# A change to a kernel

A Trainium2 kernel in raw Bass. Each change is traced through the code before it is run; then its result is given, and at the end why.

## The inputs

From the reference program:

~~~python
D_MODEL = 1024
BATCH = 1
SEQ = 256
DEPTH = 2
N_MIXERS = 2
N_META = 16
N_HEADS = 16
QK_NOPE_DIM = 64
QK_ROPE_DIM = 32
QK_HEAD_DIM = QK_NOPE_DIM + QK_ROPE_DIM
V_HEAD_DIM = 64
Q_LORA_RANK = 384
KV_LORA_RANK = 256
ROPE_THETA = 10000.0
Q_BLOCK = 128
POOL_WINDOWS = (2, 4, 8, 16)
N_POOL_GROUPS = len(POOL_WINDOWS)
POOL_GROUP_DIM = D_MODEL // N_POOL_GROUPS
D_FF = 2816
CONV_WIDTH = 3
NORM_EPS = 1e-6
N_MLA_LAYERS = len(range(0, DEPTH, N_MIXERS))
N_POOL_LAYERS = DEPTH - N_MLA_LAYERS
DEPTH_2 = 1
GLA_HEADS = 4
GLA_DK = 64
GLA_DV = 128
GLA_QK_DIM = GLA_HEADS * GLA_DK
GLA_V_DIM = GLA_HEADS * GLA_DV
GATE_RANK = 16
GATE_NORMALIZER = 16.0
CHUNK = 64
CONV_DIM = 512
IN_SPLITS = (GLA_QK_DIM, GLA_QK_DIM, GLA_V_DIM, GLA_V_DIM, GATE_RANK, CONV_DIM, CONV_DIM, CONV_DIM)
IN_DIM = sum(IN_SPLITS)
MIX_DIM = GLA_V_DIM + CONV_DIM
FFN_HIDDEN = int(math.ceil(8 * D_MODEL / 3 / 256) * 256)
PLE_DIM = 256
_drawn_inputs = setup_inputs
def setup_inputs(seed=0):
    out = dict(first_inputs(seed))
    for name, value in second_inputs(seed + 1).items():
        if name != "x":
            out[name + "_2"] = value
    return out
def setup_inputs(seed=0):
    import zlib
    import numpy as np
    out = dict(_drawn_inputs(seed))
    spreads = {}
    factors = {'ffn_conv_b': 4.541, 'b_gate_2': 7.221, 'gn_g_2': 7.096, 'ln2_g_2': 3.187, 'ln3_g_2': 8.0}
    for name, (base, spread) in spreads.items():
        noise = np.random.default_rng([zlib.crc32(name.encode()), seed]).standard_normal(out[name].shape)
        drawn = base * np.exp(spread * noise) if base else spread * noise
        out[name] = __import__('jax').numpy.asarray(drawn.astype(out[name].dtype))
    for name, factor in factors.items():
        out[name] = (out[name] * factor).astype(out[name].dtype)
    return out
~~~

## The kernel

This version passes the check below. Parts that the changes do not touch are left out, as marked.

~~~python
from contextlib import ExitStack
import numpy as np
import concourse.bass as bass
from concourse import mybir
F32 = mybir.dt.float32
F32R = mybir.dt.float32r
I32 = mybir.dt.int32
ALU = mybir.AluOpType
ACT = mybir.ActivationFunctionType
AX = mybir.AxisListType.X
LOOPED = ("e", "fpost0", "fpost1")
P = 128
D = 1024
DC = D // P
META, SEQ = 16, 256
T1 = META + SEQ
# ... lines 17 to 19 left out
NH, NOPE, ROPE, VD = 16, 64, 32, 64
QR, KVR = 384, 256
QC, KC = QR // P, KVR // P
# ... lines 23 to 29 left out
EPS = 1e-6
WINDOWS = (2, 4, 8, 16)
GH, GDK, GDV = 4, 64, 128
FAR, DIAGONAL = 7, 8
LEVEL_ORDER = [DIAGONAL] + list(range(8))
FIRST_LEVEL = LEVEL_ORDER[0]
LEVEL_BEFORE = {b: a for a, b in zip(LEVEL_ORDER, LEVEL_ORDER[1:])}
# ... lines 37 to 43 stand in the diff
    for name, n in names:
        PCOLS[name] = at
        at += n
    return at
NPAR = _place([("mix_pre0", 8), ("mix_pre1", 8), ("mix_post0", 8), ("mix_post1", 8),
# ... lines 49 to 52 left out
               ("b_gate", 2), ("conv2", 12), ("gn", 1)])
# ... lines 54 to 67 left out
FIRST_UNIT, FIRST_BLOCK, UNITS, BLOCKS = {}, {}, [], []
# ... lines 69 to 77 left out
for _i, _x in enumerate(BLOCKS):
# ... lines 79 to 81 left out
class Steps:
    def __init__(self, engine, sem, marks):
        self.engine, self.sem, self.marks = engine, sem, marks
# ... lines 85 to 92 left out
    def step(self, name=None):
        self.n += 1
        if name is not None:
            self.marks[name] = (self.engine, self.n, self.label if self.i is not None else None)
        return self.sem, 1
    def now(self):
        return self.sem, self.n if self.i is None else self.i * self.stride + self.n
def program(nc, dram, marks, final):
    ctx = ExitStack()
    with ctx:
        def sb(name, shape, dt=F32, stack=None):
            return (stack or ctx).enter_context(nc.sbuf_tensor(name, shape, dt))
# ... lines 105 to 107 left out
        def done(name, i=None):
            engine, n, loop = marks.get(name, ("scalar", 1, None))
            stride = marks.get(("stride", engine, loop), 1)
            if final and name not in marks:
                raise KeyError(name)
            if isinstance(i, tuple):
                i, n = i[0], n - i[1] * stride
            return step_sems[engine], n if i is None else i * stride + n
# ... lines 116 to 129 left out
        ident = sb("ident", [P, P])
        ones = sb("ones", [P, P])
        h = sb("h", [P, DC, T1])
        m = sb("m", [P, DC, T1])
        uh = sb("u_high", [P, DC, T1], F32R)
        ul = sb("u_low", [P, DC, T1], F32R)
# ... lines 136 to 149 stand in the diff
        mla = ExitStack()
        Q = sb("q_heads", [96, NH, T1], stack=mla)
        K = sb("k_heads", [96, NH, T1], stack=mla)
        V = sb("v_tokens", [96, 3, D], stack=mla)
# ... lines 154 to 171 left out
        pz = sb("pool_z", [P, 3, D], stack=pl)
# ... lines 173 to 178 left out
        eq = sb("gla_exp_pre", [P, 512])
        ek = sb("gla_exp_suf", [P, 512])
# ... lines 181 to 188 left out
        bank = [ctx.enter_context(nc.psum_tensor(f"bank{b}", [P, 512], F32)) for b in range(8)]
# ... lines 190 to 198 left out
        def _(sp):
            sp.dma_start(par[:, 0:DC], dram["par"][:, 0:DC]).then_inc(gains_in, 16)
            for p, cols in enumerate(first_pieces()):
# ... lines 202 to 208 left out
            for name, units, tiles, _, _ in STREAM:
                n0, cols, src = FIRST_UNIT[name], tiles * P, dram["w_" + name]
                if units < 8:
                    for u in range(units):
# ... lines 213 to 218 left out
                        if n == 1:
                            for dst, src_ in ((ident[:, :], dram["ident"]), (par[:, DC:NPAR], dram["par"][:, DC:NPAR]),
# ... lines 221 to 258 left out
        def _(pe):
# ... lines 260 to 276 left out
            def unit(n, T, xs, chunk_ready=None, middle=None, i=None, order=None):
                U = UNITS[n]
# ... lines 279 to 283 left out
                for at, k in enumerate(order or range(kc)):
# ... lines 285 to 288 left out
                    for b in range(nb):
                        hi, lo = weights(n, k * nb + b)
                        last = three(bank[BLOCKS[U["first"] + b]["bank"]][:, 0:T], hi, lo,
                                     xs[0][:, k, 0:T], xs[1][:, k, 0:T], at == 0, at == kc - 1)
                        if at == kc - 1:
                            last.then_inc(products, 1)
            def blocks_in_turn(n, T, operands, kc):
                U = UNITS[n]
                parts_ready(n)
                for b in range(U["blocks"]):
                    bank_free(U["first"] + b)
                    for k in range(kc):
                        hi, lo = weights(n, k * U["blocks"] + b)
                        rhi, rlo = operands(b, k)
# ... lines 303 to 322 stand in the diff
            def u_ready(name):
                def wait(c):
                    i, k = (c // 2, c % 2) if name == "e" and c < DC - 2 else (None, c)
# ... lines 326 to 328 left out
            def squares(a, n):
                return [acc[:, a, i * P:(i + 1) * P] for i in range(-(-n // P))]
            def ffn_up(l, T, sums_name):
# ... lines 332 to 334 left out
                norm_sums(sums_name, f"{sums_name} acc {DC - 2}", squares(0, T), True)
# ... lines 336 to 352 left out
            def piece_ready(k):
# ... lines 354 to 359 left out
                u_ready("a0")(k)
            unit(n, T1, (uh, ul), piece_ready)
# ... lines 362 to 368 stand in the diff
            for name in ("uqn", "uqr"):
                blocks_in_turn(FIRST_UNIT[name], T1, lambda b, k: (uh[:, k, :], ul[:, k, :]), QC)
# ... lines 371 to 375 left out
            for half in range(2):
                for t, (q0, nq) in enumerate(QT):
# ... lines 378 to 380 left out
                    for k in range(KC):
                        at = slice(k * D + half * 512, k * D + half * 512 + 512)
# ... lines 383 to 385 left out
                        last = nc.tensor.matmul(out, ul[:, QC + k, toks], wh[n % 2][:, at],
                                                start=False, stop=k == KC - 1)
                    last.then_inc(products, 1)
# ... lines 389 to 391 left out
            for s in range(-1, NH + 2):
                if s + 1 < NH:
# ... lines 394 to 397 left out
                    for out, (q0, nq) in ((X[0:96, 0:96], QT[0]), (X[0:96, 96:288], QT[1]), (Y[0:80, 0:T1], QT[2])):
                        last = nc.tensor.matmul(out, Q[:, g, q0:q0 + nq], K[:, g, 0:q0 + nq], start=True, stop=True)
                    last.then_inc(*S.step(f"scores {g}"))
                if s >= 2:
# ... lines 402 to 408 left out
                    for c, (k0, nk) in enumerate(QT):
                        last = nc.tensor.matmul(o[:, k0:T1], V[0:nk, c, g * VD:(g + 1) * VD],
                                                PT[0:nk, g % 2, PTOFF[c]:PTOFF[c] + T1 - k0],
                                                start=c == 0, stop=c == 2)
                    last.then_inc(*S.step(f"values {g}"))
                if 1 <= s <= NH:
# ... lines 415 to 420 left out
                    for out, t, c in ((bank[4][0:96, 0:96], 0, 0), (bank[4][0:96, 96:192], 1, 0),
# ... lines 422 to 425 left out
                        last = nc.tensor.transpose(out, src, ident[0:nq, 0:nq])
                    last.then_inc(*S.step(f"transposes {g}"))
# ... lines 428 to 433 left out
            norm_sums("post0", f"post0 acc {DC - 2}", squares(0, T1), True)
# ... lines 435 to 437 left out
            norm_sums("fpost0", f"fpost0 acc {DC - 2}", squares(0, T1), True)
# ... lines 439 to 442 left out
            for half in range(2):
                for t, (t0, nt_) in enumerate(TT):
                    b = first + half * len(TT) + t
                    bank_free(b)
                    for g in range(2 * half, 2 * half + 2):
                        out = bank[BLOCKS[b]["bank"]][0:nt_, (g % 2) * 256:(g % 2) * 256 + 256]
                        for k in range(2):
                            if t == 0:
                                u_ready("a1")(2 * g + k)
# ... lines 452 to 454 left out
                            last = nc.tensor.matmul(out, ul[:, 2 * g + k, toks], wh[n % 2][:, at],
                                                    start=False, stop=k == 1)
                    last.then_inc(products, 1)
                if half == 0:
                    norm_sums("a1", f"a1 acc {DC - 2}", squares(0, T1), True)
            pe.wait_ge(tables_in, 80)
            for c in range(DC):
# ... lines 462 to 465 left out
                for t, (t0, nt_) in enumerate(TT):
                    last = nc.tensor.matmul(bank[BLOCKS[b]["bank"]][:, t0:T1], pz[0:nt_, t, c * P:(c + 1) * P],
                                            wm[0:nt_, g, WIN_AT[t]:WIN_AT[t] + T1 - t0],
                                            start=t == 0, stop=t == len(TT) - 1)
                last.then_inc(products, 1)
            norm_sums("post1", f"post1 acc {DC - 2}", squares(0, T1), True)
# ... lines 472 to 474 left out
            norm_sums("fpost1", f"fpost1 acc {DC - 2}", squares(0, SEQ), True)
            norm_rows("fpost1", token_rows(R_BANK, SEQ))
            def level(l):
# ... lines 478 to 485 left out
                for half in range(2):
                    part = slice(64 * half, 64 * half + 64)
                    for pair in range(2):
                        for i in range(2):
# ... lines 490 to 493 left out
                            last = nc.tensor.matmul(bank[6 + half][:, o:o + P],
# ... lines 495 to 497 left out
                last.then_inc(*S.step(f"level {l} scores"))
# ... lines 499 to 502 left out
            norm_sums("g", f"g acc {DC - 2}", squares(0, T), True)
# ... lines 504 to 506 left out
            for pair in range(2):
                last = nc.tensor.matmul(bank[6][:, pair * SEQ:(pair + 1) * SEQ], wgu[:, pair * P:(pair + 1) * P],
                                        glr[0:16, :], start=True, stop=True)
            last.then_inc(*S.step("gate logits"))
            for v in range(2):
                n = FIRST_UNIT["gin_v"] + v
                parts_ready(n)
                for t in range(2):
# ... lines 515 to 517 left out
                    for k in range(DC):
# ... lines 519 to 521 left out
                        last = nc.tensor.matmul(out, ul[:, k, toks], wh[n % 2][:, at], start=False, stop=k == DC - 1)
                    last.then_inc(products, 1)
            def gla_out():
                pe.wait_ge(*done(f"level {LEVEL_ORDER[8]} kept 1"))
                pe.wait_ge(freed["a"], BLOCKS[FIRST_BLOCK["gin_v"] + 3]["freed"])
                for head in range(GH):
# ... lines 528 to 533 left out
                                     start=True, stop=False)
                    last = nc.tensor.matmul(o[:, at + P:at + 2 * P], gv[:, 1, ch],
                                            Sd[:, half, (pair * 2 + 1) * P:(pair * 2 + 2) * P], start=False, stop=True)
# ... lines 537 to 543 stand in the diff
            unit(FIRST_UNIT["gin_g"], T, us)
            level(LEVEL_ORDER[1])
            unit(FIRST_UNIT["gin_g"] + 1, T, us, None, lambda: level(LEVEL_ORDER[2]))
# ... lines 547 to 570 left out
            norm_sums("e", f"e acc {DC - 2}", squares(0, T), True)
# ... lines 572 to 574 left out
            norm_sums("out", f"out acc {DC - 2}", squares(0, T), True)
            norm_rows("out", token_rows(R_BANK, T))
        @block.scalar
        def _(act):
# ... lines 579 to 594 left out
            def square(name, c, src, T, sem_and_1, k=None, i=None):
# ... lines 596 to 603 left out
                nc.scalar.activation(sq[:, (c if k is None else k) % 2, 0:T], src, ACT.Square).then_inc(*sem_and_1)
            def u_high(name, c, T, t0, gain, k=None, i=None):
# ... lines 606 to 610 left out
                square(name, c, h[:, c, t0:t0 + T], T, S.step(f"{name} sq {label}"), k, i)
            def post(name, c, n, b, gain, k=None, i=None, stride=0, scale=None):
                T = SEQ if name == "fpost1" else T1
                src = bank[BLOCKS[b]["bank"]][:, 0:T]
                if scale is not None:
# ... lines 616 to 618 left out
                    nc.scalar.activation(sq[:, c % 2, 0:T1], src, ACT.Square, scale=scale)\
                        .then_inc(*S.step(f"{name} sq {c}"))
                else:
                    block_done(b, i, stride)
                    square(name, c, src, T, S.step(f"{name} sq {c if k is None else k}"), k, i)
                nc.scalar.activation(m[:, c, 0:T], src, ACT.Copy,
                                     scale=gain if scale is not None else pcol(gain, c)).then_inc(freed["a"], 1)
            def ffn_up(l, T, conv, skip=0):
# ... lines 627 to 631 left out
                def turn(j, place, before):
                    k, i = place
                    n = n0 + (j if i is None else 2 + int(k[1]))
                    U = UNITS[n]
# ... lines 636 to 658 left out
                nc.scalar.activation(warm[:, :], ident[:, 0:1], ACT.Silu).then_inc(*S.step())
# ... lines 660 to 674 left out
            nc.scalar.activation(warm[:, :], ones[:, 0:1], ACT.Copy).then_inc(*S.step())
            act.wait_ge(gains_in, 16)
            for p, cols in enumerate(first_pieces()):
# ... lines 678 to 685 left out
                for c in range(2 * p, 2 * p + 2):
                    u_high("a0", c, T1, 0, "mix_pre0")
# ... lines 688 to 691 left out
            for j in range(QC + KC):
# ... lines 693 to 696 left out
                nc.scalar.activation(sq[:, j % 2, 0:T1], m[:, j, :], ACT.Square).then_inc(*S.step(f"latent sq {j}"))
# ... lines 698 to 704 left out
            nc.scalar.activation(K[64:96, :, :], kr[64:96, :].unsqueeze(1).to_broadcast([32, NH, T1]), ACT.Copy)\
# ... lines 706 to 751 left out
            for c in range(DC):
                act.wait_ge(*done(f"a1 h {c}"))
                u_high("a1", c, T1, 0, "mix_pre1")
            act.wait_ge(*done("a1 1/rms"))
            for half in range(2):
                for t, (t0, nt_) in enumerate(TT):
                    b = FIRST_BLOCK["pool"] + half * len(TT) + t
                    block_done(b)
                    nc.scalar.activation(pz[0:nt_, t, half * 512:(half + 1) * 512], bank[BLOCKS[b]["bank"]][0:nt_, :],
                                         ACT.Copy, scale=nr[0:nt_, t:t + 1]).then_inc(freed["a"], 1)
# ... lines 762 to 779 left out
            nc.scalar.activation(ek[:, :], eq[:, :], ACT.Exp).then_inc(*S.step())
            act.wait_ge(*S.now())
            nc.scalar.activation(ek[:, :], ek[:, :], ACT.Ln, bias=1.0).then_inc(*S.step("gate log"))
            for v in range(2):
                for t in range(2):
                    b = FIRST_BLOCK["gin_v"] + 2 * v + t
                    block_done(b)
                    act.wait_ge(*done("g 1/rms"))
                    nc.scalar.activation(gv[:, t, v * 256:(v + 1) * 256], bank[BLOCKS[b]["bank"]][:, 0:256],
                                         ACT.Copy, scale=nr[:, t:t + 1]).then_inc(freed["a"], 1)
                high(n + 4 + v)
            def level_exps(l):
                B = 1 << l
                v = lambda t, side: t[:, :].rearrange("p (n s b) -> p n s b", s=2, b=B)[:, :, side, :]
                act.wait_ge(*done(f"level {l} sums"))
                nc.scalar.activation(v(eq, 1), v(pre, 1), ACT.Exp).then_inc(*S.step(f"level {l} exp q"))
                nc.scalar.activation(v(ek, 0), v(suf, 0), ACT.Exp).then_inc(*S.step(f"level {l} exp k"))
# ... lines 797 to 820 left out
            for pair in range(2):
# ... lines 822 to 824 left out
                step = S.step("gla out squares")
                nc.scalar.activation((eq, ek)[pair][:, :], src, ACT.Square).then_inc(*step)
# ... lines 827 to 865 left out
            for u in range(4):
# ... lines 867 to 873 left out
                for c in range(2 * u, 2 * u + 2):
                    act.wait_ge(*done(f"out h {c}"))
                    square("out", c, h[:, c, META:T1], T, S.step(f"out sq {c}"))
        @block.vector
        def _(dve):
# ... lines 879 to 893 left out
            def u_low(name, c, T, t0, gain, k=None, i=None):
                label = c if k is None else k
                dve.wait_ge(*done(f"{name} u high {label}", i))
# ... lines 897 to 945 stand in the diff
                dve.wait_ge(*S.now())
            def scaled(out, b, sem_and_1, T, i=None, stride=0):
                block_done(b, i, stride)
                nc.vector.tensor_tensor(out, bank[BLOCKS[b]["bank"]][:, 0:T], rows[:, 0:T], ALU.mult)\
                    .then_inc(*sem_and_1)
            def freed_wait(b, i=None):
# ... lines 952 to 958 stand in the diff
                    nc.vector.tensor_tensor(m[:, c, 0:Tm], m[:, c, 0:Tm], bank[R_BANK][:, 0:Tm], ALU.mult)\
                        .then_inc(*S.step(f"{name} normed {c}"))
                scale(0)
                for c in range(DC + 1):
                    if c == 1:
                        u_low(nxt, 0, T, t0, gain)
                    if c < DC:
                        dve.wait_ge(*done(f"{name} normed {c}"))
                        nc.vector.tensor_tensor(h[:, c, T1 - Tm:T1], h[:, c, T1 - Tm:T1], m[:, c, 0:Tm], ALU.add)\
                            .then_inc(*S.step(f"{nxt} h {c}"))
                    if c + 1 < DC:
                        scale(c + 1)
                    if c > 1:
# ... lines 972 to 978 stand in the diff
                    k, i = place
                    dve.wait_ge(*done(f"silu {l} {of[0]}", of[1]))
                    dve.wait_ge(*S.now())
                    value = cv[:, 1, 0:T] if conv else ur[:, 1, 2:2 + T]
                    nc.vector.tensor_tensor(xf[:, 0:T], cv[:, 0, 0:T], value, ALU.mult)\
# ... lines 984 to 989 left out
                def turn(j, place, before):
# ... lines 991 to 993 left out
                    dve.wait_ge(*S.now())
                    scaled(ur[:, 0, 2:2 + T_in], b, (freed["v"], 1), T_in, i, 4)
                    scaled(ur[:, 1, 2:2 + T_in], b + 1, (freed["v"], 1), T_in, i, 4)
                    if conv:
# ... lines 998 to 1001 left out
                        for tap in (1, 0):
                            for hf in range(2):
                                if tap == 1:
                                    dve.wait_ge(*done(f"tap 2 {l} {hf} {k}", i))
                                elif hf == 0:
                                    dve.wait_ge(*S.now())
                                nc.vector.scalar_tensor_tensor(
                                    cv[:, hf, 0:T], ur[:, hf, skip + tap:skip + tap + T], pcol(f"cw{l}", (tap * 2 + hf) * FC + j),
                                    cv[:, hf, 0:T], ALU.mult, ALU.add).then_inc(*S.step(f"taps {l} {hf} {k}"))
# ... lines 1011 to 1025 left out
            def ffn_down_lows(l):
                n0 = FIRST_UNIT[f"down{l}"]
                with dve.Fori(0, (DC - 2) // 2) as i:
                    for k in range(2):
# ... lines 1030 to 1035 stand in the diff
            nc.vector.memset(sq[:, :, :], 0.0).then_inc(*S.step())
            nc.vector.memset(acc[:, :, :], 0.0).then_inc(*S.step("constants"))
            for p, cols in enumerate(first_pieces()):
# ... lines 1039 to 1041 left out
                    nc.vector.tensor_tensor(wl[0][:, cols], raw[0][:, cols], wh[0][:, cols].bitcast(F32),
                                            ALU.subtract).then_inc(*signal)
                for c in range(2 * p, 2 * p + 2):
# ... lines 1045 to 1051 stand in the diff
                .then_inc(*S.step("pool gains"))
            for hf in range(2):
# ... lines 1054 to 1060 stand in the diff
                if j < QC + KC:
                    r = bank[R_BANK][:, 0:T1] if j < QC else bank[NORM_BANK][:, P:P + T1]
                    nc.vector.tensor_tensor(m[:, j, :], m[:, j, :], r, ALU.mult).then_inc(*S.step(f"latent {j}"))
                if j >= 1:
# ... lines 1065 to 1067 left out
                    nc.vector.scalar_tensor_tensor(ul[:, c, :], m[:, c, :], g, uh[:, c, :].bitcast(F32),
                                                   ALU.mult, ALU.subtract).then_inc(*S.step(f"c u low {c}"))
            b = FIRST_BLOCK["dkr"]
            dve.wait_ge(*S.now())
            for hf, dst in ((0, kr), (1, rb)):
                block_done(b + hf)
                nc.vector.tensor_tensor(dst[:, :], bank[BLOCKS[b + hf]["bank"]][:, 0:T1], ropeR[:, hf, :], ALU.mult)\
                    .then_inc(freed["v"], 1)
            freed_wait(b + 1)
            nc.vector.tensor_tensor(kr[:, :], kr[:, :], rb[:, :], ALU.add).then_inc(*S.step("k rope full"))
            low(4)
            low(5)
            for q4 in range(4):
                b = FIRST_BLOCK["uqr"] + 2 * q4
                for hf, dst in ((0, ra), (1, rb)):
                    block_done(b + hf)
                    if hf == 0:
                        dve.wait_ge(*S.now())
                    nc.vector.tensor_tensor(dst[:, :], bank[BLOCKS[b + hf]["bank"]][:, 0:T1], rope[:, hf, :], ALU.mult)\
                        .then_inc(freed["v"], 1)
                freed_wait(b + 1)
                for j in range(4):
                    part = slice(32 * j, 32 * j + 32)
                    nc.vector.tensor_tensor(Q[64:96, 4 * q4 + j, :], ra[part, :], rb[part, :], ALU.add)\
                        .then_inc(*S.step())
            low(6)
            for half in range(2):
                for t, (q0, nq) in enumerate(QT):
# ... lines 1096 to 1099 left out
                    nc.vector.tensor_copy(V[0:nq, t, half * 512:(half + 1) * 512], bank[BLOCKS[b]["bank"]][0:nq, :])\
                        .then_inc(freed["v"], 1)
            for s in range(NH + 4):
                if s == 3:
                    low(FIRST_UNIT["wo"] + 1)
                if s < NH:
# ... lines 1106 to 1108 left out
                    nc.vector.tensor_tensor(dv, dv, cmask[:, :].unsqueeze(1).to_broadcast([96, 2, 96]), ALU.add)\
                        .then_inc(*S.step())
                    nc.vector.tensor_tensor(Y[0:80, 192:T1], Y[0:80, 192:T1], cmask[0:80, 0:80], ALU.add)\
                        .then_inc(*S.step())
                    dve.wait_ge(*S.now())
                    for t, src in enumerate((X[0:96, 0:96], X[0:96, 96:288], Y[0:80, 0:T1])):
                        nc.vector.reduce_max(mx[0:QT[t][1], p, t:t + 1], src, AX).then_inc(*S.step())
                    dve.wait_ge(*S.now())
                    nc.vector.tensor_scalar(nb[:, p, :], mx[:, p, :], -SCALE, None, ALU.mult)\
# ... lines 1118 to 1126 left out
                if 1 <= s <= NH:
# ... lines 1128 to 1130 left out
                    dve.wait_ge(*S.now())
                    for t, w in enumerate((96, 192, T1)):
                        nq, at = QT[t][1], (0, 96, 288)[t]
                        step = S.step(f"probs {g}")
                        nc.vector.tensor_scalar(Pp[0:nq, p, at:at + w], Pp[0:nq, p, at:at + w], rc[0:nq, p, t:t + 1],
                                                None, ALU.mult).then_inc(*step)
# ... lines 1137 to 1141 left out
            for u in range(3):
                low(FIRST_UNIT["wo"] + u + 2)
            add_post("post0", "f0", "ffn_pre0", T1, 0, FIRST_UNIT["wo"] + 5)
# ... lines 1145 to 1157 stand in the diff
            for pair in range(2):
                block_done(b + 1 + pair)
                nc.vector.scalar_tensor_tensor(gq[:, pair * T:(pair + 1) * T], bank[BLOCKS[b + 1 + pair]["bank"]][:, 0:T],
                                               float(GDK) ** -0.5, rows[:, 0:T], ALU.mult, ALU.mult)\
# ... lines 1162 to 1167 left out
            for pair in range(2):
                nc.vector.tensor_scalar(pre[:, pair * T:(pair + 1) * T], bank[6][:, pair * T:(pair + 1) * T],
                                        pcol("b_gate", pair), None, ALU.add).then_inc(*S.step())
            dve.wait_ge(*S.now())
            nc.vector.scalar_tensor_tensor(eq[:, :], pre[:, :], -1.0, pre[:, :], ALU.mult, ALU.min)\
# ... lines 1173 to 1177 left out
            nc.vector.scalar_tensor_tensor(pre[:, :], pre[:, :], 0.0, ek[:, :], ALU.min, ALU.subtract)\
                .then_inc(*S.step())
            dve.wait_ge(*S.now())
            nc.vector.tensor_scalar(pre[:, :], pre[:, :], 1.0 / 16.0, None, ALU.mult).then_inc(*S.step("level 0 sums"))
            for v in range(2):
                low(n + 4 + v)
            def level_operands(l):
# ... lines 1185 to 1189 left out
                nc.vector.tensor_tensor(v(ql, 1), v(gq, 1), v(eq, 1), ALU.mult).then_inc(*S.step(f"level {l} q"))
                dve.wait_ge(*done(f"level {l} exp k"))
                nc.vector.tensor_tensor(v(kl, 0), v(gk, 0), v(ek, 0), ALU.mult).then_inc(*S.step(f"level {l} k"))
                if l < FAR:
                    nb_ = 2 * SEQ // (2 * B)
                    total = lambda side: v(pre, side)[:, :, B - 1:B].to_broadcast([P, nb_, B])
                    nc.vector.tensor_tensor(v(suf, 0), v(suf, 0), total(1), ALU.add).then_inc(*S.step())
                    dve.wait_ge(*S.now())
                    nc.vector.tensor_tensor(v(pre, 1), v(pre, 1), total(0), ALU.add)\
                        .then_inc(*S.step(f"level {l + 1} sums"))
            def level_kept(l):
                dve.wait_ge(*done(f"level {l} scores"))
                if l == DIAGONAL:
                    dve.wait_ge(*S.now())
                    dve.wait_ge(tables_in, 16 * 7)
                for half in range(2):
                    if l == FAR:
                        nc.vector.tensor_copy(S01[:, half, :], bank[6 + half][:, 0:2 * P]).then_inc(*S.step(f"level {l} kept {half}"))
                    else:
                        mask = lmask[:, min(l, 7), :].unsqueeze(1).to_broadcast([P, 4, P])
# ... lines 1210 to 1212 left out
                dve.wait_ge(*S.now())
            def conv_in(j):
# ... lines 1215 to 1219 left out
                nc.vector.tensor_tensor(ur[:, 0, 2:2 + T], ur[:, 0, 2:2 + T], ur[:, 1, 2:2 + T], ALU.mult)\
                    .then_inc(*S.step(f"conv in {j}"))
            def conv_y(j):
                dve.wait_ge(*done(f"conv tap 2 {j}"))
                for tap in (1, 0):
                    nc.vector.scalar_tensor_tensor(cv[:, 0, 0:T], ur[:, 0, tap:tap + T], pcol("conv2", 4 * tap + j),
                                                   cv[:, 0, 0:T], ALU.mult, ALU.add).then_inc(*S.step())
                    dve.wait_ge(*S.now())
                freed_wait(FIRST_BLOCK["gin_c"] + 3 * j + 2)
                nc.vector.tensor_tensor(xf[:, 0:T], xf[:, 0:T], cv[:, 0, 0:T], ALU.mult).then_inc(*S.step(f"conv y {j}"))
            def conv_y_low(j):
# ... lines 1231 to 1233 left out
                dve.wait_ge(*S.now())
# ... lines 1235 to 1251 left out
            for j in range(4):
# ... lines 1253 to 1256 left out
                if j == 3:
                    dve.wait_ge(*done("gn rows"))
                    for pair in range(2):
                        o = m[:, 4 + 2 * pair:6 + 2 * pair, 0:T]
                        nc.vector.tensor_tensor(o, o, bank[6 + pair][:, :].rearrange("p (a t) -> p a t", a=2), ALU.mult)\
                            .then_inc(*S.step())
                    dve.wait_ge(*done("gla gate"))
                    dve.wait_ge(*S.now())
                    for head in range(GH):
                        o = m[:, 4 + head, 0:T]
                        nc.vector.scalar_tensor_tensor(o, o, pcol("gn"), m[:, head, 0:T], ALU.mult, ALU.mult)\
# ... lines 1268 to 1275 left out
                conv_y_low(j)
                if j < 2:
                    level_kept(5 + 2 * j)
# ... lines 1279 to 1285 stand in the diff
                block_done(b, i, stride)
                nc.vector.tensor_tensor(h[:, c, META:T1], h[:, c, META:T1], bank[BLOCKS[b]["bank"]][:, 0:T], ALU.add)\
                    .then_inc(freed["v"], 1)
# ... lines 1289 to 1307 left out
                    u_low("e", 2 * i + k, T, META, "ln3", k, i)
                S.leave((DC - 2) // 2)
            for c in range(DC - 2, DC):
# ... lines 1311 to 1317 stand in the diff
                n = FIRST_UNIT["pgate"] + u
                for b in range(2):
                    scaled(cv[:, b, 0:T], FIRST_BLOCK["pgate"] + 2 * u + b, (freed["v"], 1), T)
                if u == 1:
                    low(n + 2)
                for b in range(2):
                    c = 2 * u + b
                    dve.wait_ge(*done(f"ple gate {c}"))
                    nc.vector.tensor_tensor(cv[:, b, 0:T], cv[:, b, 0:T], m[:, c, 0:T], ALU.mult).then_inc(*S.step())
                    dve.wait_ge(*S.now())
# ... lines 1328 to 1334 stand in the diff
                                               ALU.mult, ALU.mult).then_inc(*S.step(f"final {c}"))
        @block.gpsimd
        def _(pool):
# ... lines 1338 to 1343 left out
            def clear(after, T=T1):
                pool.wait_ge(*done(f"{after} sums"))
                nc.gpsimd.memset(acc[:, 0, 0:T], 0.0).then_inc(*S.step())
            def add_square(name, c, T, ready, a=0, k=None):
                label = c if k is None else k
                pool.wait_ge(*ready)
                pool.wait_ge(*S.now())
                step = S.step(f"{name} acc {label}")
                nc.gpsimd.tensor_tensor(acc[:, a, 0:T], acc[:, a, 0:T], sq[:, label % 2, 0:T], ALU.add).then_inc(*step)
# ... lines 1353 to 1359 left out
            def down(l, T):
                n0, b0, name = FIRST_UNIT[f"down{l}"], FIRST_BLOCK[f"down{l}"], f"fpost{l}"
                with pool.Fori(0, (DC - 2) // 2) as i:
                    S.enter(f"down{l}", i)
                    for k in range(2):
                        add_square(name, 2 * i + k, T, done(f"{name} sq {k}", i), k=k)
                        low(n0 + k + 2, i)
                    S.leave((DC - 2) // 2)
                for c in range(DC - 2, DC):
                    if c < DC - 1:
                        add_square(name, c, T, done(f"{name} sq {c}"))
                    low(n0 + c + 2)
            pool.wait_ge(*done("constants"))
            for c in range(DC - 1):
                add_square("a0", c, T1, done(f"a0 sq {c}"))
            low(0)
            low(1)
            clear("a0")
            low(2)
            for j in range(QC + KC):
                pool.wait_ge(*done(f"latent sq {j}"))
                pool.wait_ge(*S.now())
                step = S.step("kv squares" if j == QC + KC - 1 else f"latent acc {j}")
                a = 0 if j < QC else 1
                nc.gpsimd.tensor_tensor(acc[:, a, 0:T1], acc[:, a, 0:T1], sq[:, j % 2, 0:T1], ALU.add).then_inc(*step)
# ... lines 1385 to 1387 left out
            for u in range(4):
                for c in range(2 * u, min(2 * u + 2, DC - 1)):
                    add_square("post0", c, T1, done(f"post0 sq {c}"))
                low(FIRST_UNIT["wo"] + u + 2)
            clear("post0")
            for c in range(DC - 1):
                add_square("f0", c, T1, done(f"f0 sq {c}"))
# ... lines 1395 to 1398 left out
            for c in range(DC - 1):
                add_square("a1", c, T1, done(f"a1 sq {c}"))
            clear("a1")
            for b in range(DC - 1):
                add_square("post1", b, T1, done(f"post1 sq {b}"))
            low(FIRST_UNIT["pool"] + 2)
            clear("post1")
            for c in range(DC - 1):
                add_square("f1", c, SEQ + HISTORY, done(f"f1 sq {c}"))
# ... lines 1408 to 1412 left out
            for c in range(DC - 1):
                add_square("g", c, T, done(f"g sq {c}"))
# ... lines 1415 to 1417 left out
            for u in range(4):
                low(FIRST_UNIT["wout"] + u + 2)
                for c in range(2 * u, min(2 * u + 2, DC - 1)):
                    add_square("f2", c, T, done(f"f2 sq {c}"))
# ... lines 1422 to 1425 left out
            with pool.Fori(0, (DC - 2) // 2) as i:
                S.enter("down2", i)
                for k in range(2):
                    low(n0 + k + 2, i)
                    add_square("e", 2 * i + k, T, done(f"e sq {k}", i), k=k)
                S.leave((DC - 2) // 2)
            for c in range(DC - 2, DC):
                low(n0 + c + 2)
                if c < DC - 1:
                    add_square("e", c, T, done(f"e sq {c}"))
# ... lines 1436 to 1438 left out
            for c in range(DC - 1):
                add_square("out", c, T, done(f"out sq {c}"))
def _tiles(w, nb, order="kb"):
    kc, units = w.shape[0] // P, w.shape[1] // (nb * P)
# ... lines 1443 to 1445 left out
def _layout(x):
# ... lines 1447 to 1453 left out
    a["w_dq"] = _tiles(dqkv[:, 0:QR], 3)
    a["w_dkv"] = _tiles(dqkv[:, QR:QR + KVR], 2)
    krope = np.arange(QR + KVR, QR + KVR + ROPE)
# ... lines 1457 to 1493 left out
    par.update(q_norm=f("mla_q_norm")[0], kv_norm=f("mla_kv_norm")[0], pool_scale=f("pool_scale")[0],
               ln1=f("ln1_g_2")[0], ln2=f("ln2_g_2")[0], ln3=f("ln3_g_2")[0], lnf=f("lnf_g_2"),
               b_gate=f("b_gate_2")[0], conv2=f("conv_w_2")[0], gn=f("gn_g_2")[0])
    a["par"] = np.ascontiguousarray(np.concatenate([_columns(par[name]) for name in PCOLS], axis=1))
    a["ident"] = np.eye(P, dtype=np.float32)
    inv = (1.0 / (np.float32(10000.0) ** (np.arange(0, ROPE, 2, dtype=np.float32) / ROPE))).astype(np.float32)
# ... lines 1500 to 1532 left out
~~~

## The check

Each version is built for the chip and then run in the instruction-level simulator with its race detector on. The run must end, and the outputs must be finite and agree with the reference within bounds. A version can fail by a data race, a semaphore race, a deadlock, NaN or inf, wrong values, a read of memory that it has not written, or a refusal by the build. The simulator fills memory that was never written with NaN and refuses most reads of bytes that still belong to an earlier tile. The race detector takes semaphore waits and drains, with what follows from them, as order. Queue order serves between TensorE's matmuls and transposes, except in the row-tile case below; on another engine it does not order a compute instruction's write after an earlier compute instruction's read, whatever the distance. It also counts as data races, when nothing orders them, two engines on one PSUM bank and 32-partition quadrant, reads included; two matmuls from different row tiles of one tiling mode into one bank and quadrant; and two Pool instructions in which different Q7 cores both read or both write the same 16 partitions, the cores being counted from each operand's start partition. A wait on an engine's compute instruction covers its earlier compute instructions. Most reads of SBUF or PSUM bytes last written under another tensor's name are refused, padding included.

## Change 1, to the kernel above

~~~diff
--- before.py
+++ after.py
@@ -37,7 +37,10 @@
 SLOT = 24 * P
 NORM_BANK, R_BANK = 6, 7
 GUESS, GUESS_A, GUESS_B = 0x5F1FFFF9, 0.703952253, 2.38924456
+FACTOR = -GUESS_A * 3.0 / 8.0
 PIECES = DC // 2
+OVER_D, OVER_Q, OVER_KV, OVER_HEAD = range(4)
+MEAN_OF = (D, QR, KVR, GDV)
 PCOLS = {}
 def _place(names):
     at = 0
@@ -136,14 +139,14 @@
         acc = sb("acc", [P, 2, 3 * P])
         sq = sb("sq", [P, 2, 3 * P])
         rows = sb("r_rows", [P, T1])
-        nx = sb("norm_x", [P, 8])
-        nh = sb("norm_half", [P, 8])
         nt = sb("norm_t", [P, 8])
+        eps_w = sb("eps_weights", [P, P])
+        over = sb("mean_weights", [P, len(MEAN_OF)])
+        row_ident = sb("row_ident", [P, P])
         ny = sb("norm_y", [P, 8])
         nr = sb("norm_1_by_rms", [P, 8])
         warm = sb("warm", [P, 1])
         psg = sb("pool_gains", [P, 8])
-        diag = sb("norm_diag", [P, 8 * P])
         ur = sb("conv_in", [P, 2, 2 + T1])
         cv = sb("conv_out", [P, 2, T1])
         xf = sb("x_full", [P, T1])
@@ -303,20 +306,27 @@
                         last = three(bank[BLOCKS[U["first"] + b]["bank"]][:, 0:T], hi, lo, rhi, rlo,
                                      k == 0, k == kc - 1)
                     last.then_inc(products, 1)
-            def norm_sums(name, after, squares, last_chunk=False):
+            def norm_sums(name, after, squares, last_chunk=False, over_what=None):
+                n, sums = len(squares), bank[NORM_BANK]
+                what = over_what or [OVER_D] * n
+                nc.tensor.matmul(sums[:, 0:n], eps_w[:, :], ones[:, 0:n], start=True, stop=False,
+                                 skip_group_check=True)
                 pe.wait_ge(*done(after))
                 for c, x in enumerate(squares):
-                    last = nc.tensor.matmul(bank[NORM_BANK][:, c:c + 1], x, ones[:, 0:1], start=True, stop=True)
+                    last = nc.tensor.matmul(sums[:, c:c + 1], x, over[:, what[c]:what[c] + 1], start=False,
+                                            stop=not last_chunk and c == n - 1, skip_group_check=True)
                 if last_chunk:
                     pe.wait_ge(*done(f"{name} sq {DC - 1}"))
-                    for c in range(len(squares)):
-                        last = nc.tensor.matmul(bank[NORM_BANK][:, 8 + c:9 + c], sq[:, (DC - 1) % 2, c * P:(c + 1) * P],
-                                                ones[:, 0:1], start=True, stop=True)
+                    for c in range(n):
+                        last = nc.tensor.matmul(sums[:, c:c + 1], sq[:, (DC - 1) % 2, c * P:(c + 1) * P],
+                                                over[:, OVER_D:OVER_D + 1], start=False, stop=c == n - 1,
+                                                skip_group_check=True)
                 last.then_inc(*S.step(f"{name} sums"))
             def norm_rows(name, outs):
-                pe.wait_ge(*done(f"{name} diagonal"))
+                pe.wait_ge(*done(f"{name} inverse"))
                 for c, out in enumerate(outs):
-                    last = nc.tensor.matmul(out, ones[:, :], diag[:, c * P:c * P + out.shape[1]], start=True, stop=True)
+                    last = nc.tensor.matmul(out, ny[:, c:c + 1].to_broadcast([P, P]), row_ident[:, 0:out.shape[1]],
+                                            start=True, stop=True)
                 last.then_inc(*S.step(f"{name} rows"))
             def token_rows(b, n, at=0):
                 return [bank[b][:, at + i * P:at + min((i + 1) * P, n)] for i in range(-(-n // P))]
@@ -362,7 +372,8 @@
             norm_sums("a0", f"a0 acc {DC - 2}", squares(0, T1), True)
             unit(n + 1, T1, (uh, ul), None, lambda: norm_rows("a0", token_rows(R_BANK, T1)))
             unit(n + 2, T1, (uh, ul), None,
-                 lambda: norm_sums("c", "kv squares", squares(0, T1) + squares(1, T1)))
+                 lambda: norm_sums("c", "kv squares", squares(0, T1) + squares(1, T1),
+                                   over_what=[OVER_Q] * 3 + [OVER_KV] * 3))
             norm_rows("c", token_rows(R_BANK, T1) + token_rows(NORM_BANK, T1, P))
             for k in range(QC):
                 u_ready("c")(k)
@@ -537,7 +548,8 @@
                 last.then_inc(*S.step("gla out"))
             def gla_norm_sums():
                 norm_sums("gn", "gla out squares",
-                          [(eq, ek)[c // 4][:, (c % 4) * P:(c % 4 + 1) * P] for c in range(8)])
+                          [(eq, ek)[c // 4][:, (c % 4) * P:(c % 4 + 1) * P] for c in range(8)],
+                          over_what=[OVER_HEAD] * 8)
             def gla_norm_rows():
                 norm_rows("gn", [bank[6 + c // 4][:, (c % 4) * P:(c % 4 + 1) * P] for c in range(8)])
             level(LEVEL_ORDER[0])
@@ -897,49 +909,33 @@
                 nc.vector.scalar_tensor_tensor(ul[:, c, 0:T], h[:, c, t0:t0 + T], pcol(gain, c),
                                                uh[:, c, 0:T].bitcast(F32), ALU.mult, ALU.subtract)\
                     .then_inc(*S.step(f"{name} u low {label}"))
-            def norm(name, slices):
-                n = slices[-1][1]
-                parts = name not in ("c", "gn")
+            def norm(name, n):
                 dve.wait_ge(*done(f"{name} sums"))
-                for c0, c1, inv in slices:
-                    nc.vector.tensor_scalar(nx[:, c0:c1], bank[NORM_BANK][:, c0:c1], inv, EPS, ALU.mult, ALU.add)\
-                        .then_inc(*S.step())
-                dve.wait_ge(*S.now())
-                if parts:
-                    nc.vector.scalar_tensor_tensor(nx[:, 0:n], bank[NORM_BANK][:, 8:8 + n], slices[0][2], nx[:, 0:n],
-                                                   ALU.mult, ALU.add).then_inc(*S.step())
-                    dve.wait_ge(*S.now())
-                x, ax, t, y = nx[:, 0:n], nh[:, 0:n], nt[:, 0:n], ny[:, 0:n]
+                x, t, y = bank[NORM_BANK][:, 0:n], nt[:, 0:n], ny[:, 0:n]
                 nc.vector.tensor_scalar(t.bitcast(I32), x.bitcast(I32), 1, None, ALU.arith_shift_right)\
                     .then_inc(*S.step())
-                nc.vector.tensor_scalar(ax, x, GUESS_A * GUESS_A, None, ALU.mult).then_inc(*S.step())
                 dve.wait_ge(*S.now())
                 nc.vector.tensor_scalar(y.bitcast(I32), t.bitcast(I32), -1.0, float(GUESS), ALU.mult, ALU.add)\
                     .then_inc(*S.step())
-                def times_y(by):
-                    dve.wait_ge(*S.now())
-                    nc.vector.tensor_tensor(t, y, y, ALU.mult).then_inc(*S.step())
-                    dve.wait_ge(*S.now())
-                    nc.vector.tensor_tensor(t, t, by, ALU.mult).then_inc(*S.step())
-                    dve.wait_ge(*S.now())
-                times_y(x)
+                dve.wait_ge(*S.now())
+                nc.vector.tensor_tensor(t, y, y, ALU.mult).then_inc(*S.step())
+                dve.wait_ge(*S.now())
+                nc.vector.tensor_tensor(t, x, t, ALU.mult).then_inc(*S.step())
+                dve.wait_ge(*S.now())
                 nc.vector.scalar_tensor_tensor(y, t, -GUESS_B, y, ALU.add, ALU.mult).then_inc(*S.step())
-                times_y(ax)
+                dve.wait_ge(*S.now())
+                nc.vector.tensor_tensor(t, y, y, ALU.mult).then_inc(*S.step())
+                dve.wait_ge(*S.now())
+                nc.vector.scalar_tensor_tensor(t, x, GUESS_A * GUESS_A, t, ALU.mult, ALU.mult).then_inc(*S.step())
+                dve.wait_ge(*S.now())
                 nc.vector.scalar_tensor_tensor(t, t, -10.0 / 3.0, t, ALU.add, ALU.mult).then_inc(*S.step())
                 dve.wait_ge(*S.now())
-                nc.vector.scalar_tensor_tensor(y, t, 5.0, y, ALU.add, ALU.mult).then_inc(*S.step())
-                dve.wait_ge(*S.now())
+                nc.vector.scalar_tensor_tensor(y, t, 5.0, y, ALU.add, ALU.mult).then_inc(*S.step(f"{name} inverse"))
                 if name in ("a1", "g"):
-                    nc.vector.tensor_scalar(nr[:, 0:n], y, -GUESS_A * 3.0 / 8.0, None, ALU.mult)\
-                        .then_inc(*S.step(f"{name} 1/rms"))
-                if name == "a1":
-                    return
-                for c in range(n):
-                    step = S.step(f"{name} diagonal")
-                    nc.vector.tensor_scalar(diag[:, c * P:(c + 1) * P], ident[:, :], ny[:, c:c + 1],
-                                            -GUESS_A * 3.0 / 8.0, ALU.mult, ALU.mult).then_inc(*step)
-            def one(T, a=0):
-                return [(a, a + -(-T // P), 1.0 / D)]
+                    dve.wait_ge(*S.now())
+                    nc.vector.tensor_scalar(nr[:, 0:n], y, FACTOR, None, ALU.mult).then_inc(*S.step(f"{name} 1/rms"))
+            def tiles_of(T):
+                return -(-T // P)
             def keep_rows(name, T):
                 dve.wait_ge(*done(f"{name} rows"))
                 nc.vector.tensor_copy(rows[:, 0:T], bank[R_BANK][:, 0:T]).then_inc(*S.step())
@@ -952,7 +948,7 @@
                 dve.wait_ge(freed["v"], BLOCKS[b]["freed"] if i is None else 4 * i + BLOCKS[b]["freed"])
             def add_post(name, nxt, gain, T, t0, unit):
                 Tm = SEQ if name == "fpost1" else T1
-                norm(name, one(Tm))
+                norm(name, tiles_of(Tm))
                 low(unit)
                 dve.wait_ge(*done(f"{name} rows"))
                 def scale(c):
@@ -972,7 +968,7 @@
                         u_low(nxt, c - 1, T, t0, gain)
             def ffn_up(l, T, conv, name, skip=0):
                 n0, T_in = FIRST_UNIT[f"up{l}"], T + skip
-                norm(name, one(T_in))
+                norm(name, tiles_of(T_in))
                 low(n0 + 2, None, f"first high {l} 0")
                 keep_rows(name, T_in)
                 def x_full(place, of):
@@ -1030,6 +1026,9 @@
                         low(n0 + k + 2, i)
                 low(n0 + DC)
             nc.vector.memset(ones[:, :], 1.0).then_inc(*S.step())
+            nc.vector.memset(eps_w[:, :], EPS / P).then_inc(*S.step())
+            for i, n in enumerate(MEAN_OF):
+                nc.vector.memset(over[:, i:i + 1], 1.0 / n).then_inc(*S.step())
             nc.vector.memset(ur[:, :, :], 0.0).then_inc(*S.step())
             nc.vector.memset(mx[:, :, :], 0.0).then_inc(*S.step())
             nc.vector.memset(sm[:, :, :], 1.0).then_inc(*S.step())
@@ -1045,7 +1044,8 @@
                     u_low("a0", c, T1, 0, "mix_pre0")
             low(1)
             dve.wait_ge(tables_in, 64)
-            norm("a0", one(T1))
+            nc.vector.tensor_scalar(row_ident[:, :], ident[:, :], FACTOR, None, ALU.mult).then_inc(*S.step())
+            norm("a0", tiles_of(T1))
             low(2)
             keep_rows("a0", T1)
             nc.vector.tensor_tensor(psg[:, :], pcol("pool_scale", 0, 8), pcol("mix_post1", 0, 8), ALU.mult)\
@@ -1054,7 +1054,7 @@
                 nc.vector.tensor_tensor(ropeR[:, hf, :], rope[:, hf, :], rows[:, :], ALU.mult).then_inc(*S.step())
             for j in range(QC + KC):
                 scaled(m[:, j, :], FIRST_BLOCK["dq"] + j, (freed["v"], 1), T1)
-            norm("c", [(0, 3, 1.0 / QR), (3, 6, 1.0 / KVR)])
+            norm("c", 6)
             low(3)
             dve.wait_ge(*done("c rows"))
             for j in range(QC + KC + 1):
@@ -1145,13 +1145,13 @@
             ffn_up(0, T1, True, "f0")
             ffn_down_lows(0)
             add_post("fpost0", "a1", "mix_pre1", T1, 0, FIRST_UNIT["down0"] + DC + 1)
-            norm("a1", one(T1))
+            norm("a1", tiles_of(T1))
             add_post("post1", "f1", "ffn_pre1", SEQ + HISTORY, META - HISTORY, FIRST_UNIT["pool"] + 2)
             ffn_up(1, SEQ, True, "f1", HISTORY)
             ffn_down_lows(1)
             T = SEQ
             add_post("fpost1", "g", "ln1", T, META, FIRST_UNIT["down1"] + DC + 1)
-            norm("g", one(T))
+            norm("g", tiles_of(T))
             keep_rows("g", T)
             n, b = FIRST_UNIT["gin_a"], FIRST_BLOCK["gin_a"]
             scaled(glr[:, :], b, (freed["v"], 1), T)
@@ -1279,7 +1279,7 @@
                 if j == 0:
                     level_operands(6)
                 if j == 2:
-                    norm("gn", [(0, 8, 1.0 / GDV)])
+                    norm("gn", 8)
                 if j == 3:
                     low(n + 8 + j)
             def add_block(c, b, i=None, stride=0):
@@ -1311,7 +1311,7 @@
                 add_block(c, b0 + c)
                 low(n0 + c + 2)
                 u_low("e", c, T, META, "ln3")
-            norm("e", one(T))
+            norm("e", tiles_of(T))
             low(FIRST_UNIT["pgate"] + 2)
             keep_rows("e", T)
             for u in range(4):
@@ -1328,7 +1328,7 @@
                     nc.vector.tensor_tensor(h[:, c, META:T1], h[:, c, META:T1], cv[:, b, 0:T], ALU.add)\
                         .then_inc(*S.step(f"out h {c}"))
                 dve.wait_ge(*S.now())
-            norm("out", one(T))
+            norm("out", tiles_of(T))
             dve.wait_ge(*done("out rows"))
             for c in range(DC):
                 nc.vector.scalar_tensor_tensor(m[:, c, 0:T], h[:, c, META:T1], pcol("lnf", c), bank[R_BANK][:, 0:T],
~~~

### Trace

1. The hunks in order.
 - Constants: `FACTOR`, the `OVER_*` indices and `MEAN_OF`.
 - SBUF: `nx`, `nh` and `diag` go; `eps_w` [128,128], `over` [128,4] and `row_ident` [128,128] come.
 - `norm_sums`: an opening matmul of `eps_w` by `ones` into `bank[NORM_BANK]` (bank 6), columns 0:n, placed before `pe.wait_ge(*done(after))`; later matmuls accumulate with weights from `over`.
 - `norm_rows`: waits for "inverse"; stationary operand is a broadcast column of `ny`, moving operand is `row_ident`.
 - Callers "c" and "gn" pass `over_what`.
 - `norm`: reads bank 6 directly as x; drops `nx`, `nh` and the diagonal writes.
 - Callers pass counts. New memsets fill `eps_w` and `over`; `row_ident` is written after `tables_in` reaches 64.

2. Space: `diag` was 8*128*4 = 4096 bytes per partition. The new tiles add 512 + 512 + 16, and 64 more go with `nx` and `nh`. Use shrinks, so this closes at once.

3. First writes. `eps_w` and `over` are memset on the Vector engine straight after `ones`, before the "constants" step and before every `u_low("a0", ...)`. On TensorE the first `unit(n, T1, (uh, ul), piece_ready)` goes through `u_ready("a0")(k)` before `norm_sums("a0", ...)` is issued, and `ul` is the Vector engine's product. That wait covers the earlier memsets. `row_ident` reads `ident` after `dve.wait_ge(tables_in, 64)` and is read by TensorE only after "a0 inverse", a later Vector step. Each of the three names has its bytes.

4. Arithmetic of the sums. The opening matmul gives 128 * EPS/128 * 1 = EPS in columns 0:n on all 128 partitions. Its `start=True` clears the bank's bits and sets those of columns 0:n; the Trainium skill's PSUM page says later matmuls without the flag add where the bit is set. For n = 3 with `last_chunk`, c = 0, 1, 2 add acc/1024, then c = 0, 1, 2 add the last chunk, with stop at c = 2. For "c", `what` is 1,1,1,2,2,2, giving 1/384 and 1/256. For "gn", eight columns get 1/128. No other start falls inside the group. The values agree with the old formula.

5. Does the padding of the third token tile give NaN? Tokens 272 to 383 of `sq` and `acc` are memset to zero, so x = EPS there and the inverse root is finite. `norm_rows` computes sum over k of ny[k,c] * FACTOR * ident[k,n] = FACTOR * ny[n,c]; with 16 columns in the last tile the remaining partitions meet zeros. The value is right.

6. The new `norm` chain. Each dependent pair has `dve.wait_ge(*S.now())` between: shift to t, y from t, t = y*y, t = x*t, y = (t - B)*y, t = y*y, t = x*A²*t, t = (t - 10/3)*t, y = (t + 5)*y. `ax` becomes x times the immediate `GUESS_A * GUESS_A`, the same product. Each instruction has at most one PSUM tensor input, and every output is in SBUF. For "a1" and "g" a wait precedes `nr`. All x reads are over before "inverse".

7. Next writers of `ny` against TensorE's reads: `norm` first waits for its own "sums", and the sums come after the previous `norm_rows` on TensorE. For "a1" no rows are formed, but `act.wait_ge(*done("a1 1/rms"))` precedes the `pz` copies, from which the pool and post1 data follow. Closed.

8. The moved write: the EPS matmul into bank 6 now precedes the wait on `after`. Which earlier readers of bank 6 did that wait hold off?
 - "c": the Vector reads of "a0" end by "a0 inverse", which `norm_rows("a0", ...)` waited for in the preceding unit. Closed.
 - "post0": the "c" rows in bank 6 are read by "latent 3" and "latent 4"; the `c u low` values come after them, and attention and wo depend on those. Closed as far as bank 6's printed uses go.
 - "post1": the pool matmuls read `pz`, written by ScalarE after "a1 1/rms". That closes given the wait for `pz`, which falls in unprinted lines.
 - "f0", "f1", "e", "out": the preceding norm's rows on TensorE waited for its inverse where printed.

9. "gn" differs. Here `after` is "gla out squares", a ScalarE step. What does ScalarE read there? The printed line is `nc.scalar.activation((eq, ek)[pair][:, :], src, ACT.Square)`, 512 columns of `src` per pair. The GLA output is written by matmuls into `o[:, at + P:at + 2 * P]`; four heads of 256 columns are 1024 fp32, which is two whole banks.

10. Which banks? The lines that bind `o` and `src` are left out. Around them `gla_out` waits for `level {LEVEL_ORDER[8]} kept 1`, which is level 7, the last read of `bank[6 + half]`, and for `gin_v`'s freed count, which guards `gv`. No printed wait frees a rotating block's bank there. Two whole banks indexed by pair, guarded by the end of the Vector reads of banks 6 and 7, match banks 6 and 7. The later `bank[6 + pair]` multiply into `m[:, 4 + 2 * pair:6 + 2 * pair, 0:T]` has the same layout. So `src` for pair 0 is very probably bank 6, whole.

11. Run it so. TensorE issues the outputs, with "gla out" as the last increment. ScalarE then reads bank 6 for pair 0 and bank 7 for pair 1. TensorE reaches `gla_norm_sums` and issues `matmul(sums[:, 0:8], eps_w, ones[:, 0:8], start=True)`, writing bank 6, columns 0 to 7, on all four quadrants. The only printed wait for those reads, "gla out squares", comes after it. Before the change the first write to bank 6 followed that wait.

12. Could another wait order it? The calls between `gla_out` and `gla_norm_sums` are in unprinted lines. A unit there waits for its bank to be freed and for its operands. Only a wait on ScalarE's Square of bank 6 or on its later compute work, or on something derived from either, would serve. The conv blocks' frees come from earlier trips, and the norm chain itself needs the sums. No printed line gives such a wait. The PSUM page of the Trainium skill makes a TensorE write beside a ScalarE read of one bank and quadrant a collision, and TensorE program order says nothing of ScalarE's read. If the write also wins in time, the squares of columns 0:8 are taken from EPS.

13. After "gn", `norm_sums("f2", ...)` also writes early, but the GN rows in bank 6 are read by the Vector engine before the last wout operands are formed, and the wout unit precedes it. Closed.

14. Is the broadcast stationary operand legal? `ny[:, c:c + 1].to_broadcast([P, P])` keeps dim 0 as the partitions, with step 0 along the free dimension. It is fp32 like its moving operand. Nothing in the Trainium skill forbids a zero step along the free dimension of a read operand.

15. Weighing. The arithmetic, first writes and space hold. The one exposed access is the EPS matmul at "gn", moved ahead of the only printed wait that orders it after ScalarE's reads of the GLA output. The bank assignment is inferred from the two-bank size and the level 7 wait, and an unprinted wait could still close it. The forecast is a race on bank 6 between TensorE's write and ScalarE's read, ahead of any wrong value.

Verdict before the run: it fails with a data race (chance of passing: 27 in 100).

### Result

The version failed with a data race.

~~~text
PsumBankConflict: PSUM bank conflict (core 0): PE WRITE(bank6) and the earlier Activation READ(bank6) both use PSUM bank 6, partitions 0-31, and nothing orders them: the earlier instruction is Activation instruction #601 and engine PE is only synchronized with Activation instructions through #599.
Prior Instruction I-5845 : ACT Activation out=[dt.float32@gla_exp_pre_set:[[512, 128], [1, 512]]] in=[dt.float32@bank6_set:[[512, 128], [1, 512]], 0, 1, 0] func=ActivationFunctionType.Square  update:S[scalar_steps]++1
Current Instruction I-3588 :  PE Matmult out=[dt.float32@bank6_set:[[512, 128], [1, 8]]] in=[dt.float32@ones_set:[[128, 128], [1, 8]], dt.float32@eps_weights_set:[[128, 128], [1, 128]]] start_tensor_calc=True stop_tensor_calc=False tile_size=(128, 128) tile_position=(0, 0) 
~~~

## Trying a fix

Step 11 found this fault: the PE Matmult of `ones` and `eps_weights` into eight columns of bank 6 precedes the wait for the Square, Activation #601; PE is synchronized only through #599. The wait on `after` must precede the opening matmul, in the helper all callers share.

~~~diff
--- before.py
+++ after.py
@@ -310,7 +310,7 @@
                 n, sums = len(squares), bank[NORM_BANK]
                 what = over_what or [OVER_D] * n
+                pe.wait_ge(*done(after))
                 nc.tensor.matmul(sums[:, 0:n], eps_w[:, :], ones[:, 0:n], start=True, stop=False,
                                  skip_group_check=True)
-                pe.wait_ge(*done(after))
                 for c, x in enumerate(squares):
                     last = nc.tensor.matmul(sums[:, c:c + 1], x, over[:, what[c]:what[c] + 1], start=False,
~~~

The name "gla out squares" keeps the step of the second Square, so its wait covers both pairs before TensorE writes bank 6, as before the change. The other callers regain their old order too. No count or space changes, and the EPS sum stays. The remaining risk is a fault hidden so far: `norm` now reads bank 6 until its last steps, and left-out lines could touch it. Printed row matmuls wait for "inverse", so a pass is likely. Chance of passing: 88 in 100.

The patched version passed the check.

The run confirms that the patched order passes the check, with the new EPS group kept; the patched version was not run on a chip. The patch cures the fault. It gives up the opening matmul's place ahead of the wait, for every caller of `norm_sums`, though only "gn" was reported. The report names no other caller, and no run moved the wait for "gn" alone. No other printed place needs mending.

## Why change 1 failed

The deciding rule is in the check: two engines on one PSUM bank and quadrant need an order, reads included. Before the change, the first write to bank 6 in `norm_sums` followed `pe.wait_ge(*done(after))`, which protected the square.

The PSUM page named in step 12 says the chip does not arbitrate: overlapping accesses raise `PSUM_COLLISION` and the reader mostly gets wrong data. A chip is exposed to that harm; that was not run.

The trace in hindsight. The forecast was right. Steps 9 to 11 decided it and hold. Step 10 inferred the bank of `src` because the binding lines are left out; the message confirms bank 6, whole. Step 12 left room for an unprinted ordering wait; the message rules it out. Step 8 rested partly on unprinted lines for "post1", and step 13 on the order of the wout work; the patched version moves the wait for every caller, so neither decides anything.

To carry over. When an accumulation group gains a new opening matmul, check that it follows the wait that guarded the group's old first write, or is ordered in another way after the bank's earlier accesses by other engines, for every caller, including one whose awaited producer reads the very bank being opened.
